# Hybrid block: gated FFNs around parallel differential attention and state-space mixer

A Trainium2 kernel in Tile, and a series of changes to it. Each change is traced through the code, then its result is given.

The kernel keeps the 272-token activation transposed in `hT` and streams 1024-column weight tiles through `load_raw` and `split`, which cut each into a rounded `hi` and a remainder `lo` so that float32r matmuls recover near-float32 products in five "acc" PSUM tiles. Around the projections, smaller work (norms, convolution, state-space scan, rope, attention heads) waits in the queue `bg`; `step` traces it between weight tiles against a credit of `STEP` = 1.5, capped at 3, and `need` forces a labelled step. Scratch tiles share tags: 8 "t" slots, 14 "u" slots and 3 "ps" banks, each granted at the first write in code order. Tile derives the waits between engines from the data, and `pe` and `close_run` additionally pin some TensorE instructions to program order. The queue therefore decides where a step stands in the code, and with it the place of its tiles in every tag.

## The inputs

The reference program's inputs, by name, type and shape:

~~~text
x: float32 [1, 256, 2048]
meta_tokens: float32 [16, 2048]
ffn1_norm: float32 [1, 2048]
ffn1_w_gate: float32 [1, 2048, 5632]
ffn1_w_up: float32 [1, 2048, 5632]
ffn1_w_down: float32 [1, 5632, 2048]
mix_norm: float32 [1, 2048]
w_in: float32 [1, 2048, 5648]
q_norm: float32 [1, 64]
k_norm: float32 [1, 64]
lambda_q1: float32 [1, 64]
lambda_k1: float32 [1, 64]
lambda_q2: float32 [1, 64]
lambda_k2: float32 [1, 64]
attn_out_norm: float32 [1, 128]
conv_w: float32 [1, 4, 1536]
conv_b: float32 [1, 1536]
dt_bias: float32 [1, 16]
a_log: float32 [1, 16]
d_skip: float32 [1, 16]
ssd_norm: float32 [1, 1024]
w_out: float32 [1, 2048, 2048]
ffn2_norm: float32 [1, 2048]
ffn2_w_gate: float32 [1, 2048, 5632]
ffn2_w_up: float32 [1, 2048, 5632]
ffn2_w_down: float32 [1, 5632, 2048]
~~~

## The kernel

This version passes the check below.

~~~python
import math
from collections import deque
from contextlib import ExitStack
import concourse.bass as bass
import concourse.tile as tile
from concourse import mybir
from concourse._compat import with_exitstack
F32 = mybir.dt.float32
F32R = mybir.dt.float32r
BF16 = mybir.dt.bfloat16
I32 = mybir.dt.int32
AF = mybir.ActivationFunctionType
ALU = mybir.AluOpType
AX = mybir.AxisListType
P = 128
D = 2048
KC = D // P
SEQ = 256
META = 16
T = SEQ + META
CHUNK = 64
DFF = 5632
NF = DFF // P
SWEEPS = ((0, 24), (24, NF))
EPS = 1e-6
ROOT_MAX = 1.8446743e19
NH = 8
HD = 64
NSH = 16
LAM_INIT = 0.8 - 0.6 * math.exp(-0.3 * 0)
ROPE_THETA = 500000.0
ROT = 16
RAW_BUFS = 5
HL_BUFS = 4
STEP = 1.5
WARM = 12
C_ID, C_Z, C_TRI, C_COS, C_SIN, C_SCAN, C_N = 0, 128, 160, 288, 560, 832, 1104
R_MIX, R_F2, R_SSD, R_CW, R_CB, R_AN, R_QN, R_KN, R_DS, R_DT, R_AL, R_LAM, R_N = (
    0, 16, 32, 40, 88, 100, 101, 102, 103, 111, 127, 143, 399)
OQ, OK, OV, OZ, OX = 0, 1024, 2048, 3072, 4096
def _plan():
    plan = []
    def add(name, k0, k1, col, kk=2, cols=512):
        plan.extend((name, k * P, kk, col, cols) for k in range(k0, k1, kk))
    def ffn(i):
        for fa, fb in SWEEPS:
            for f in range(fa, fb, 4):
                add(f"ffn{i}_w_gate", 0, KC, f * P)
                add(f"ffn{i}_w_up", 0, KC, f * P)
            for dg in range(4):
                add(f"ffn{i}_w_down", fa, fb, dg * 512)
    ffn(1)
    for g in range(3):
        add("w_in", 0, KC, OX + g * 512)
    for o in (OZ, OK, OQ, OV):
        add("w_in", 0, KC, o)
        add("w_in", 0, KC, o + 512)
    for k0 in (8, 0):
        for dg in range(4):
            add("w_out", k0, k0 + 8, dg * 512)
    ffn(2)
    return plan
TT = ((0, P), (P, P), (2 * P, T - 2 * P))
@with_exitstack
def hymba_block(ctx: ExitStack, tc: tile.TileContext, h0, pars, consts, dtw, wts, out):
    nc = tc.nc
    cp = ctx.enter_context(tc.tile_pool(name="cp", bufs=1))
    wp = ctx.enter_context(tc.tile_pool(name="wp", bufs=3))
    up = ctx.enter_context(tc.tile_pool(name="up", bufs=14))
    sp = ctx.enter_context(tc.tile_pool(name="sp", bufs=2))
    acc_pool = ctx.enter_context(tc.tile_pool(name="acc", bufs=5, space=bass.MemoryType.PSUM))
    ps_pool = ctx.enter_context(tc.tile_pool(name="ps", bufs=3, space=bass.MemoryType.PSUM))
    dp = ctx.enter_context(tc.tile_pool(name="dp", bufs=1, space=bass.MemoryType.DRAM))
    uid = [0]
    def nm(s):
        uid[0] += 1
        return f"{s}_{uid[0]}"
    n_acc = [0]
    def acc_tile():
        n_acc[0] += 1
        return acc_pool.tile([P, 512], F32, tag=f"acc{n_acc[0] % 5}", name=nm("acc"), bufs=1)
    def ps_tile():
        return ps_pool.tile([P, 512], F32, tag="ps", name=nm("ps"))
    def slot(shape, dt=F32):
        return up.tile(shape, dt, tag="u", name=nm("u"))
    class Lazy(dict):
        def __init__(self, shape, dt=F32):
            self.args = shape, dt
        def __missing__(self, i):
            self[i] = slot(*self.args)
            return self[i]
    def tmp(tag, shape, bufs=2, dt=F32):
        return sp.tile(shape, dt, tag=tag, name=nm(tag), bufs=bufs)
    def row_tmp(n=T, m=P):
        return tmp("t", [P, T + 4], 8)[0:m, 0:n]
    def bc(ap, shape):
        return ap.to_broadcast(shape)
    plan = [(kk, cols) for _, _, kk, _, cols in _plan()]
    W = {"raw": 0, "split": 0, "use": 0, "ahead": 1, "raws": {}, "tiles": {}}
    def load_raw(upto):
        while W["raw"] < min(upto, len(plan)):
            i = W["raw"]
            kk, cols = plan[i]
            raw = wp.tile([P, kk, cols], F32, tag="raw", name=nm("raw"), bufs=RAW_BUFS)
            nc.sync.dma_start(raw, wts[i].rearrange("p (k c) -> p k c", k=kk))
            W["raws"][W["raw"]] = raw
            W["raw"] += 1
    def split(upto):
        while W["split"] < min(upto, len(plan)):
            i = W["split"]
            load_raw(i + 1)
            raw = W["raws"].pop(i)
            kk, cols = plan[i]
            hi = wp.tile([P, kk, cols], F32R, tag="hi", name=nm("hi"), bufs=HL_BUFS)
            nc.scalar.copy(hi, raw)
            lo = wp.tile([P, kk, cols], F32R, tag="lo", name=nm("lo"), bufs=HL_BUFS)
            nc.vector.tensor_tensor(lo, raw, hi.bitcast(F32), ALU.subtract)
            W["tiles"][i] = hi, lo
            W["split"] += 1
    def wtile():
        i = W["use"]
        W["use"] += 1
        load_raw(i + RAW_BUFS)
        split(i + 1 + W["ahead"])
        return W["tiles"].pop(i)
    bg = deque()
    nop = lambda: None
    done = set()
    credit = [0.0]
    def later(cost, fn, *args, label=None):
        bg.append((cost, lambda: fn(*args), label))
    def later_first(cost, fn, *args):
        bg.appendleft((cost, lambda: fn(*args), None))
    def run_one():
        cost, fn, label = bg.popleft()
        fn()
        if label:
            done.add(label)
        return cost
    def step():
        credit[0] = min(credit[0] + STEP, 2 * STEP)
        while bg and credit[0] > 0:
            credit[0] -= run_one()
    def need(label):
        while label not in done:
            run_one()
    def mm3(ps, st_hi, st_lo, mv_hi, mv_lo, first, last):
        close_run(nc.tensor.matmul(ps, st_hi, mv_hi, start=first, stop=False))
        nc.tensor.matmul(ps, st_hi, mv_lo, start=False, stop=False)
        nc.tensor.matmul(ps, st_lo, mv_hi, start=False, stop=last)
    def mm2(ps, st_hi, st_lo, mv, first, last):
        close_run(nc.tensor.matmul(ps, st_hi, mv, start=first, stop=False))
        nc.tensor.matmul(ps[:, SEQ:2 * SEQ], st_lo, mv[:, 0, :], start=False, stop=last)
    run_open = [False]
    def pe(ins):
        tc.keep_in_program_order(ins)
        run_open[0] = True
    def close_run(ins):
        if run_open[0]:
            tc.keep_in_program_order(ins)
            run_open[0] = False
    def project(t0):
        accs = [acc_tile() for _ in range(4)]
        for kt in range(KC // 2):
            hi, lo = wtile()
            for c in range(4):
                for k in range(2):
                    kc = 2 * kt + k
                    w = hi[:, k, c * P:(c + 1) * P], lo[:, k, c * P:(c + 1) * P]
                    if t0:
                        mm2(accs[c], *w, y[:, kc, :, t0:T], kc == 0, kc == KC - 1)
                    else:
                        mm3(accs[c][:, 0:T], *w, yh[:, kc, :], yl[:, kc, :], kc == 0, kc == KC - 1)
            step()
        return accs if t0 else [a[:, 0:T] for a in accs]
    def join(dst, ps):
        nc.scalar.copy(dst, ps[:, SEQ:2 * SEQ])
        nc.vector.tensor_tensor(dst, ps[:, 0:SEQ], dst, ALU.add)
    ones = cp.tile([P, P], F32, name="ones")
    nc.vector.memset(ones, 1.0)
    hx = cp.tile([P, KC + KC * T], F32, name="hx")
    pf1 = hx[:, 0:KC]
    hflat = hx[:, KC:]
    hT = hflat.rearrange("p (k t) -> p k t", k=KC)
    for i in range(KC // 2):
        a, b_ = (KC + 2 * T * i) * (i > 0), KC + 2 * T * (i + 1)
        nc.sync.dma_start(hx[:, a:b_], h0[:, a:b_])
        load_raw(min(i + 1, RAW_BUFS))
    cst = cp.tile([P, C_TRI], F32, name="cst")
    nc.gpsimd.dma_start(cst, consts[:, 0:C_TRI])
    ident = cst[:, C_ID:C_ID + P]
    zsel = cst[:, C_Z:C_Z + 32]
    pcol = cp.tile([P, R_N], F32, name="pcol")
    nc.gpsimd.dma_start(pcol, pars)
    dsk = pcol[:, R_DS:R_DS + 8]
    lam_in = pcol[:, R_LAM:R_N].rearrange("p (i d) -> p i d", i=4)
    warm = ps_tile()
    for _ in range(WARM):
        nc.tensor.matmul(warm[:, 0:P], ones, ones, start=True, stop=True)
    wcol = cp.tile([P, 1], F32, name="wcol")
    nc.scalar.copy(wcol, ones[:, 0:1])
    def pc(i):
        return pcol[:, i:i + 1]
    y = cp.tile([P, KC, 2, T], F32R, name="y")
    yh, yl = y[:, :, 0, :], y[:, :, 1, :]
    ssq = cp.tile([P, T], F32, name="ssq")
    rm = cp.tile([P, T], F32, name="rm")
    def new_y(kc, wcol, t0, sums):
        h = hT[:, kc, t0:T]
        nc.scalar.activation(yh[:, kc, t0:T], h, AF.Copy, scale=pc(wcol + kc))
        nc.vector.scalar_tensor_tensor(yl[:, kc, t0:T], h, pc(wcol + kc), yh[:, kc, t0:T].bitcast(F32),
                                       ALU.mult, ALU.subtract)
        if sums and kc == 0:
            nc.scalar.activation(ssq[:, t0:T], h, AF.Square)
        elif sums:
            q = row_tmp(T - t0)
            nc.scalar.activation(q, h, AF.Square)
            nc.vector.tensor_tensor(ssq[:, t0:T], ssq[:, t0:T], q, ALU.add)
    def rsqrt(v, s, r):
        nc.vector.tensor_scalar(s.bitcast(I32), v.bitcast(I32), 1, None, ALU.logical_shift_right)
        nc.vector.tensor_scalar(r.bitcast(I32), s.bitcast(I32), -1.0, 1597463007.0, ALU.mult, ALU.add)
        nc.vector.tensor_scalar(v, v, -0.5, None, ALU.mult)
        for _ in range(3):
            nc.vector.tensor_tensor(s, r, v, ALU.mult)
            nc.vector.tensor_tensor(s, s, r, ALU.mult)
            nc.vector.scalar_tensor_tensor(r, s, 1.5, r, ALU.add, ALU.mult)
    def rstd_of(v, width, r):
        nc.vector.tensor_scalar(v, v, 1.0 / width, EPS, ALU.mult, ALU.add)
        rsqrt(v, tmp("rc", [P, 5])[:, 0:v.shape[1]], r)
    def spread(r, spans, dst, label=None, own=False):
        ds = []
        for i, (t0, n) in enumerate(spans):
            d = (tmp("zd", [P, P], 2) if own else row_tmp(P, P))[0:n, 0:n]
            nc.vector.tensor_scalar(d, ident[0:n, 0:n], r[0:n, i:i + 1], None, ALU.mult)
            ds.append(d)
        def finish():
            ps = ps_tile()
            for d, (t0, n) in zip(ds, spans):
                nc.tensor.matmul(ps[:, t0:t0 + n], ones[0:n, :], d, start=True, stop=True)
            nc.scalar.copy(dst, ps[:, 0:dst.shape[1]])
        bg.appendleft((0.7, finish, label))
        bg.appendleft((1.5, nop, None))
    def col_sums(s, spans, v):
        ps = ps_tile()
        for i, (t0, n) in enumerate(spans):
            nc.tensor.matmul(ps[0:n, 2 * i:2 * i + 2], s[:, t0:t0 + n], ones[:, 0:2], start=True, stop=True)
        for i, (t0, n) in enumerate(spans):
            nc.vector.tensor_copy(v[0:n, i:i + 1], ps[0:n, 2 * i:2 * i + 1])
    def y_piece(i):
        for kc in (2 * i, 2 * i + 1):
            h, w = hT[:, kc, :], pf1[:, kc:kc + 1]
            nc.scalar.activation(yh[:, kc, :], h, AF.Copy, scale=w)
            nc.vector.scalar_tensor_tensor(yl[:, kc, :], h, w, yh[:, kc, :].bitcast(F32), ALU.mult, ALU.subtract)
    def square(kc):
        if kc == 0:
            tc.keep_in_program_order(nc.scalar.activation(ssq, hT[:, kc, :], AF.Square))
        else:
            q = row_tmp()
            tc.keep_in_program_order(nc.scalar.activation(q, hT[:, kc, :], AF.Square))
            nc.vector.tensor_tensor(ssq, ssq, q, ALU.add)
    rmv, rmc = (cp.tile([P, 5], F32, name=n) for n in ("rmv", "rmc"))
    def norm_a(spans):
        nc.vector.memset(rmv, 1.0)
        col_sums(ssq, spans, rmv)
    def norm_b():
        rstd_of(rmv, float(D), rmc)
    ZT = ((0, P), (P, P))
    y_piece(0)
    y_piece(1)
    for i in range(2, KC // 2):
        later(1.5, y_piece, i)
    for kc in range(0, KC, 4):
        later(1.5, lambda kc=kc: [square(k) for k in range(kc, kc + 4)])
    later(1.5, nop)
    later(1.5, norm_a, TT)
    later(1.5, norm_b)
    later(1.5, lambda: spread(rmc, TT, rm, "rm1"))
    def ffn(t0, evac):
        n = T - t0
        for si, (fa, fb) in enumerate(SWEEPS):
            gs = []
            for f in range(fa, fb, 4):
                pg = project(t0)
                sg = slot([P, 4, n])
                early = W["ahead"] == 1
                W["ahead"] = HL_BUFS - 1
                if t0:
                    for c in range(4):
                        join(sg[:, c, :], pg[c])
                        pg[c] = sg[:, c, :]
                for c in range(4):
                    if early:
                        nc.scalar.copy(sg[:, c, :], pg[c])
                    else:
                        nc.vector.tensor_tensor(sg[:, c, :], pg[c], rm[:, t0:T], ALU.mult)
                        nc.scalar.activation(sg[:, c, :], sg[:, c, :], AF.Silu)
                pu = project(t0)
                if early:
                    need("rm1")
                    for c in range(4):
                        nc.vector.tensor_tensor(sg[:, c, :], sg[:, c, :], rm, ALU.mult)
                        nc.scalar.activation(sg[:, c, :], sg[:, c, :], AF.Silu)
                gh, gl = slot([P, 4, n], F32R), slot([P, 4, n], F32R)
                if t0:
                    us = [row_tmp(SEQ) for _ in range(4)]
                    for c in range(4):
                        join(us[c], pu[c])
                    pu = us
                for c in range(4):
                    nc.vector.tensor_tensor(sg[:, c, :], pu[c], sg[:, c, :], ALU.mult)
                    nc.scalar.copy(gh[:, c, :], sg[:, c, :])
                    nc.vector.tensor_tensor(gl[:, c, :], sg[:, c, :], gh[:, c, :].bitcast(F32), ALU.subtract)
                gs.append((gh, gl))
            evac(si, fa, fb, gs)
    def evac1(si, fa, fb, gs):
        for dg in range(4):
            accs = [acc_tile() for _ in range(4)]
            for f in range(fa, fb, 2):
                hi, lo = wtile()
                gh, gl = gs[(f - fa) // 4]
                for c in range(4):
                    for k in range(2):
                        j = (f - fa) % 4 + k
                        mm3(accs[c][:, 0:T], hi[:, k, c * P:(c + 1) * P], lo[:, k, c * P:(c + 1) * P],
                            gh[:, j, :], gl[:, j, :], f + k == fa, f + k == fb - 1)
            ts = []
            for c in range(4):
                t = row_tmp()
                nc.vector.scalar_tensor_tensor(t, accs[c][:, 0:T], 0.5, rm, ALU.mult, ALU.mult)
                ts.append(t)
            for c in range(4):
                kc = dg * 4 + c
                nc.vector.tensor_tensor(hT[:, kc, :], hT[:, kc, :], ts[c], ALU.add)
                if si == 1:
                    new_y(kc, R_MIX, 0, True)
    ffn(0, evac1)
    mc = slot([P, C_N - C_TRI])
    nc.gpsimd.dma_start(mc, consts[:, C_TRI:C_N])
    tri = mc[:, 0:P]
    cos_t = mc[:, C_COS - C_TRI:C_COS - C_TRI + T]
    sin_t = mc[:, C_SIN - C_TRI:C_SIN - C_TRI + T]
    scan_m = mc[0:NSH, C_SCAN - C_TRI:C_SCAN - C_TRI + T]
    def small(name, n=1):
        return cp.tile([P, n], F32, name=name)
    ls, nlam, il, leps, lthr, an8 = small("ls", 2), small("nlam"), small("il"), small("leps"), small("lthr"), small("an8")
    ea = small("ea", NSH)
    lamv = small("lamv", 2)
    shuf = [i ^ 8 for i in range(32)]
    def small_params():
        lp = lam_in[:, 0::2, :]
        tc.keep_in_program_order(nc.vector.tensor_tensor(lp, lp, lam_in[:, 1::2, :], ALU.mult))
        nc.vector.reduce_sum(ls, lp, axis=AX.X)
        nc.scalar.activation(ls, ls, AF.Exp)
        tc.keep_in_program_order(nc.scalar.activation(ea, pcol[:, R_AL:R_AL + NSH], AF.Exp))
        nc.vector.tensor_tensor(nlam, ls[:, 0:1], ls[:, 1:2], ALU.subtract)
        nc.vector.tensor_scalar(nlam, nlam, LAM_INIT, -1.0, ALU.add, ALU.mult)
        nc.vector.scalar_tensor_tensor(il, nlam, -1.0, nlam, ALU.mult, ALU.max)
        nc.vector.tensor_scalar(il, il, 1.0, None, ALU.max)
        nc.vector.reciprocal(il, il)
        nc.vector.tensor_tensor(nlam, nlam, il, ALU.mult)
        nc.vector.tensor_copy(lamv[:, 0:1], il)
        nc.vector.tensor_copy(lamv[:, 1:2], nlam)
        nc.vector.tensor_scalar(leps, il, il, EPS, ALU.mult, ALU.mult)
        nc.vector.tensor_scalar(leps, leps, 1e-37, None, ALU.max)
        nc.vector.tensor_scalar(lthr, il, ROOT_MAX, None, ALU.mult)
        nc.vector.tensor_tensor(lthr, lthr, lthr, ALU.mult)
        tc.keep_in_program_order(nc.vector.tensor_scalar(an8, pc(R_AN), 1.0 - LAM_INIT, None, ALU.mult))
    later(1.5, nop)
    later(1.0, norm_a, TT + ((META, P), (META + P, P)))
    later(1.0, norm_b)
    later(0.7, lambda: spread(rmc, TT, rm, "rm"))
    later(1.0, small_params)
    st = {"A": {}}
    dcol = cp.tile([P, 3, NSH], F32, name="dcol")
    dacol = cp.tile([P, 3, NSH], F32, name="dacol")
    a64 = cp.tile([NSH, T], F32, name="a64")
    brow = cp.tile([P, T], F32, name="brow")
    bcol = cp.tile([P, 3, P], F32, name="bcol")
    nc.gpsimd.memset(bcol[:, 2, :], 0.0)
    ends = [META - 1 + CHUNK * i for i in range(5)]
    def dt_1():
        ps = ps_tile()
        for i, (t0, n) in enumerate(TT):
            nc.tensor.transpose(ps[0:n, i * P:(i + 1) * P], dt_r[:, t0:t0 + n], ident)
        nc.vector.memset(dcol, 0.0)
        for i, (t0, n) in enumerate(TT):
            part = ps[0:n, i * P:(i + 1) * P].rearrange("p (q h) -> p h q", q=4)[:, 0:NSH, :]
            nc.vector.reduce_sum(dcol[0:n, i, :], part, axis=AX.X)
            nc.vector.tensor_tensor(dcol[0:n, i, :], dcol[0:n, i, :], pcol[0:n, R_DT:R_DT + NSH], ALU.add)
    def dt_2():
        sh = [P, 3, NSH]
        e, m, q = tmp("de", sh, 1), tmp("dm", sh, 1), tmp("dq", sh, 1)
        v = dcol
        nc.vector.scalar_tensor_tensor(e, v, -1.0, v, ALU.mult, ALU.max)
        nc.scalar.activation(e, e, AF.Exp, scale=-1.0)
        nc.vector.tensor_scalar(m, e, 2.0, None, ALU.add)
        nc.vector.reciprocal(m, m)
        nc.vector.tensor_tensor(e, e, m, ALU.mult)
        nc.vector.tensor_tensor(m, e, e, ALU.mult)
        nc.vector.tensor_scalar(v, v, 0.0, None, ALU.max)
        nc.vector.tensor_scalar(q, m, 1.0 / 15.0, None, ALU.mult)
        for k in (13.0, 11.0, 9.0, 7.0, 5.0, 3.0):
            nc.vector.scalar_tensor_tensor(q, q, 1.0 / k, m, ALU.add, ALU.mult)
        nc.vector.scalar_tensor_tensor(q, q, 1.0, e, ALU.add, ALU.mult)
        nc.vector.scalar_tensor_tensor(v, q, 2.0, v, ALU.mult, ALU.add)
        nc.vector.scalar_tensor_tensor(dacol, v, -1.0, bc(ea.unsqueeze(1), sh), ALU.mult, ALU.mult)
    def dt_3():
        ps = ps_tile()
        for i, (t0, n) in enumerate(TT):
            nc.tensor.transpose(ps[0:NSH, t0:t0 + n], dacol[0:n, i, :], ident[0:n, 0:n])
        nc.vector.tensor_tensor_scan(a64, scan_m, ps[0:NSH, 0:T], 0.0, ALU.mult, ALU.add)
        a_d = dp.tile([NSH, SEQ], F32, name="a_d")
        nc.gpsimd.dma_start(a_d, a64[:, META:T])
        st["a_d"] = a_d
    def dt_4():
        r, na = row_tmp(T, NSH), row_tmp(T, NSH)
        nc.vector.tensor_scalar(r[:, 0:META], a64[:, 0:META], -1.0, a64[:, 15:16], ALU.mult, ALU.add)
        for c in range(1, 4):
            lo_ = META + (c - 1) * CHUNK
            nc.vector.tensor_scalar(r[:, lo_:lo_ + CHUNK], a64[:, lo_:lo_ + CHUNK], -1.0,
                                    a64[:, ends[c]:ends[c] + 1], ALU.mult, ALU.add)
        nc.vector.tensor_scalar(na, a64, -1.0, None, ALU.mult)
        nc.gpsimd.memset(brow, -1e30)
        for c in range(1, 5):
            row = brow[32 * (c - 1):32 * (c - 1) + NSH, :]
            s0 = META + (c - 1) * CHUNK
            nc.vector.tensor_copy(row[:, s0:s0 + CHUNK], na[:, s0:s0 + CHUNK])
            if c > 1:
                s00 = s0 - CHUNK
                e = a64[:, ends[c - 1]:ends[c - 1] + 1]
                prev = brow[32 * (c - 2):32 * (c - 2) + NSH, :]
                nc.vector.tensor_scalar(row[:, 0:s00], prev[:, 0:s00], e, None, ALU.add)
                nc.vector.tensor_copy(row[:, s00:s0], r[:, s00:s0])
            else:
                nc.vector.tensor_copy(row[:, 0:s0], r[:, 0:s0])
    def dt_5():
        ps = ps_tile()
        for i, (t0, n) in enumerate(TT):
            nc.tensor.transpose(ps[0:n, i * P:(i + 1) * P], brow[:, t0:t0 + n], ident)
        nc.scalar.copy(bcol[:, 0:2, :].rearrange("p a b -> p (a b)"), ps[:, 0:2 * P])
        nc.scalar.copy(bcol[0:16, 2, :], ps[0:16, 2 * P:3 * P])
    def load_A(q):
        t = slot([P, 4, SEQ])
        nc.gpsimd.dma_start(t, st["a_d"][4 * q:4 * q + 4, :].partition_broadcast(P))
        st["A"][q] = t
    wdt = row_tmp(KC * NSH + 16)
    dt_r = row_tmp()
    def dt_w():
        nc.gpsimd.dma_start(wdt, dtw)
        w = wdt[:, 0:KC * NSH].rearrange("p (k h) -> p k h", h=NSH)
        nc.vector.tensor_tensor(w, w, bc(pcol[:, R_MIX:R_MIX + KC].unsqueeze(2), [P, KC, NSH]), ALU.mult)
    def dt_mm():
        ps = ps_tile()
        for kc in range(KC):
            i = kc % 4
            nc.tensor.matmul(ps[32 * i:32 * i + 32, 0:T], wdt[:, kc * NSH:kc * NSH + 32], hT[:, kc, :],
                             start=kc < 4, stop=kc >= KC - 4)
        nc.vector.tensor_tensor(dt_r, ps[:, 0:T], rm, ALU.mult)
    dt_w()
    later(1.0, dt_mm)
    later(0.7, dt_1)
    later(2.0, dt_2)
    later(0.7, nop)
    later(0.7, dt_3)
    later(2.0, dt_4)
    later(0.7, dt_5)
    xs = Lazy([P, 4, T])
    def conv_a(ps):
        xp = tmp("t", [P, T + 4], 8)
        nc.gpsimd.memset(xp[:, 0:3], 0.0)
        nc.vector.tensor_tensor(xp[:, 3:3 + T], ps, rm, ALU.mult)
        return xp
    def conv_b_(xp, ch):
        c = row_tmp()
        nc.scalar.activation(c, xp[:, 0:T], AF.Copy, scale=pc(R_CW + ch))
        for k in range(1, 4):
            nc.vector.scalar_tensor_tensor(c, xp[:, k:k + T], pc(R_CW + 12 * k + ch), c, ALU.mult, ALU.add)
        nc.scalar.activation(xs[ch // 4][:, ch % 4, :], c, AF.Silu, bias=pc(R_CB + ch))
    for g in range(3):
        pj = project(0)
        need("rm")
        xps = [conv_a(p) for p in pj]
        for c in range(4):
            later(1.35, conv_b_, xps[c], 4 * g + c, label=f"conv{4 * g + c}")
    Xd = Lazy([P, 1024])
    later(0.1, lambda: nc.gpsimd.memset(Xd[2], 0.0))
    def x_step(c):
        ps = ps_tile()
        src = xs[c // 4][:, c % 4, :]
        for i, (t0, n) in enumerate(TT):
            nc.tensor.transpose(ps[0:n, i * P:(i + 1) * P], src[:, t0:t0 + n], ident)
        for i, (t0, n) in enumerate(TT):
            nc.vector.tensor_tensor(Xd[i][0:n, c * P:(c + 1) * P].rearrange("p (h e) -> p h e", h=2),
                                    ps[0:n, i * P:(i + 1) * P].rearrange("p (h e) -> p h e", h=2),
                                    bc(dcol[0:n, i, 2 * c:2 * c + 2].unsqueeze(2), [n, 2, 64]), ALU.mult)
    S = [cp.tile([P, 416], F32, name=f"S_{g}") for g in range(2)]
    def cb_step(g):
        B, C = xs[2][:, g, :], xs[2][:, 2 + g, :]
        ps = ps_tile()
        nc.tensor.matmul(ps[:, 0:256], B[:, 0:P], C[:, META:T], start=True, stop=True)
        nc.tensor.matmul(ps[:, 256:400], B[:, P:2 * P], C[:, P:T], start=True, stop=True)
        nc.tensor.matmul(ps[0:16, 400:416], B[:, 2 * P:T], C[:, 2 * P:T], start=True, stop=True)
        nc.gpsimd.memset(S[g][:, 400:416], 0.0)
        nc.scalar.copy(S[g][:, 0:400], ps[:, 0:400])
        nc.vector.tensor_tensor(S[g][:, 0:P - META], ps[:, 0:P - META], tri[:, META:P], ALU.mult)
        nc.vector.tensor_tensor(S[g][:, 256:384], ps[:, 256:384], tri, ALU.mult)
        nc.vector.tensor_tensor(S[g][0:16, 400:416], ps[0:16, 400:416], tri[0:16, 0:16], ALU.mult)
    es = {}
    def ssd_exp(c):
        for h in (2 * c, 2 * c + 1):
            A = st["A"][h // 4][:, h % 4, :]
            def b(i, n, ch):
                return bcol[0:n, i, 32 * (ch - 1) + h:32 * (ch - 1) + h + 1]
            e = tmp("se", [P, 416], 4)
            for i, n, ch, o, l, k in ((0, P, 1, 0, 0, 64), (0, P, 2, 64, 64, 64), (1, P, 2, 256, 112, 16),
                                      (1, P, 3, 272, 128, 64), (1, P, 4, 336, 192, 64), (2, P, 4, 400, 240, 16)):
                nc.vector.tensor_scalar(e[0:n, o:o + k], A[0:n, l:l + k], b(i, n, ch), 0.0, ALU.add, ALU.min)
            for ch in (3, 4):
                l = (ch - 1) * CHUNK
                nc.scalar.activation(e[:, l:l + CHUNK], A[:, l:l + CHUNK], AF.Exp, bias=b(0, P, ch))
            nc.scalar.activation(e[:, 0:P], e[:, 0:P], AF.Exp)
            nc.scalar.activation(e[:, 256:416], e[:, 256:416], AF.Exp)
            nc.vector.tensor_tensor(e, e, S[h // 8], ALU.mult)
            es[h] = e
    def ssd_mm(c):
        py = ps_tile()
        for i, n, o, l in ((0, P, 0, 0), (1, P, 256, 112), (2, P, 400, 240)):
            for j in range(2):
                h = 2 * c + j
                nc.tensor.matmul(py[j * 64:(j + 1) * 64, l:SEQ], Xd[i][0:n, h * 64:(h + 1) * 64],
                                 es[h][0:n, o:o + SEQ - l], start=i == 0, stop=i == 2)
        y = xs[c // 4][:, c % 4, META:T]
        nc.vector.scalar_tensor_tensor(y, y, dsk[:, c:c + 1], py[:, 0:SEQ], ALU.mult, ALU.add)
    later(0.7, cb_step, 0)
    later(0.7, cb_step, 1)
    for c in range(8):
        later(0.6, x_step, c)
    later(0.1, lambda: (load_A(0), load_A(1)))
    kT = Lazy([P, 4, T])
    qz0, qz1 = Lazy([P, 4, SEQ]), Lazy([P, 4, SEQ])
    def qk_evac(pj, g, dst, wi):
        sqs = []
        if wi == 0:
            for s in range(2):
                nc.gpsimd.memset(dst[s][g][(1 - s) * HD:(2 - s) * HD, :, :], 0.0)
            ts = [row_tmp(SEQ) for _ in range(4)]
            for c in range(4):
                join(ts[c], pj[c])
            pj = ts
        for c in range(4):
            p = pj[c]
            sq = row_tmp(p.shape[1])
            nc.scalar.activation(sq, p, AF.Square)
            if wi == 0:
                nc.scalar.activation(dst[0][g][0:HD, c, :], p[0:HD, :], AF.Copy, scale=pc(R_QN)[0:HD])
                nc.vector.tensor_scalar(dst[1][g][HD:P, c, :], p[HD:P, :], pc(R_QN)[HD:P], None, ALU.mult)
            else:
                nc.vector.tensor_scalar(dst[0][g][:, c, :], p, pc(R_KN), None, ALU.mult)
            sqs.append(sq)
        return sqs
    def qk_stat(sqs):
        ps = ps_tile()
        n = sqs[0].shape[1]
        for c, sq in enumerate(sqs):
            nc.tensor.matmul(ps[32 * c:32 * c + 32, 0:n], zsel, sq, start=True, stop=True)
        rows = row_tmp(n)
        nc.scalar.copy(rows, ps[:, 0:n])
        return rows
    def qk_turn(rows, g, spans, stat):
        ps = ps_tile()
        for i, (t0, n) in enumerate(spans):
            nc.tensor.transpose(ps[0:n, i * P:(i + 1) * P], rows[:, t0:t0 + n], ident)
        for i, (t0, n) in enumerate(spans):
            nc.vector.tensor_copy(stat[0:n, i, 8 * g:8 * g + 8].rearrange("p (h s) -> p h s", s=2),
                                  ps[0:n, i * P:(i + 1) * P].rearrange("p (h s) -> p h s", s=32)[:, :, 0:2])
    def rope_in(dst, g, n):
        d = dp.tile([2, ROT, 4, T], F32, name=nm("rope"))
        a = row_tmp(n)
        for half in range(2):
            nc.gpsimd.dma_start(d[half][:, :, 0:n], dst[half][g][half * HD:half * HD + ROT, :, :])
        for half in range(2):
            nc.gpsimd.dma_start(a[half * HD:(half + 1) * HD, :],
                                d[half].rearrange("r c t -> c r t")[:, :, 0:n])
        return a
    def rope(a, dst, g, t0):
        n = T - t0
        b_ = row_tmp(n)
        nc.vector.stream_shuffle(b_, a, shuf)
        nc.vector.tensor_tensor(b_, b_, sin_t[:, t0:T], ALU.mult)
        nc.vector.tensor_tensor(a, a, cos_t[:, t0:T], ALU.mult)
        nc.vector.tensor_tensor(a, a, b_, ALU.add)
        d = dp.tile([P, T], F32, name=nm("roped"))
        nc.gpsimd.dma_start(d[:, 0:n], a)
        for half in range(2):
            nc.gpsimd.dma_start(dst[half][g][half * HD:half * HD + ROT, :, :],
                                d[half * HD:(half + 1) * HD, 0:n].rearrange("(c r) t -> r c t", c=4))
    kst, qst = cp.tile([P, 3, 16], F32, name="kst"), cp.tile([P, 2, 16], F32, name="qst")
    rq = cp.tile([P, 2, 16], F32, name="rq")
    def head_rstd(stat, r, cols, scale):
        k = len(cols)
        s_ = tmp("hs", [P, 3, 16], 1)[:, 0:k, :]
        for i, c in enumerate(cols):
            nc.vector.tensor_scalar(stat[:, i, :], stat[:, i, :], rmc[:, c:c + 1], rmc[:, c:c + 1], ALU.mult, ALU.mult)
        nc.vector.tensor_scalar(stat, stat, 1.0 / HD, EPS, ALU.mult, ALU.add)
        rsqrt(stat, s_, r)
        for i, c in enumerate(cols):
            nc.vector.tensor_scalar(r[:, i, :], r[:, i, :], rmc[:, c:c + 1], scale, ALU.mult, ALU.mult)
    def k_rstd():
        r = tmp("kr", [P, 3, 16], 1)
        head_rstd(kst, r, (0, 1, 2), 1.0)
        st["kr"] = r
    def k_rows():
        ps = ps_tile()
        for i, (t0, n) in enumerate(TT):
            nc.tensor.transpose(ps[0:16, t0:t0 + n], st["kr"][0:n, i, :], ident[0:n, 0:n])
        rows = row_tmp(T, 16)
        nc.scalar.copy(rows, ps[0:16, 0:T])
        d = dp.tile([16, T], F32, name="k_d")
        nc.gpsimd.dma_start(d, rows)
        for g in range(2):
            t = slot([P, 4, T])
            for half in range(2):
                nc.gpsimd.dma_start(
                    t[half * HD:(half + 1) * HD, :, :],
                    d.rearrange("(h two) t -> two h t", two=2)[half, 4 * g:4 * g + 4, :].partition_broadcast(HD))
            st["kb", g] = t
    def k_scale(g):
        nc.vector.tensor_tensor(kT[g], kT[g], st["kb", g], ALU.mult)
    ws, wT = {}, {}
    def scores(h, j):
        kw = 144 if j == 0 else T
        w = tmp("sw", [P, 2, T], 3)
        mx, sm = tmp("mx", [P, 2]), tmp("sm", [P, 2], 3)
        if j == 0:
            both = ps_tile()[:, 0:2 * kw].rearrange("p (s k) -> p s k", s=2)
            pss = [both[:, s, :] for s in range(2)]
        else:
            pss = [ps_tile()[:, 0:kw] for _ in range(2)]
        for s in range(2):
            pe(nc.tensor.matmul(pss[s], (qz0, qz1)[s][h // 4][:, h % 4, j * P:(j + 1) * P], kT[h // 4][:, h % 4, 0:kw],
                                start=True, stop=True))
        if j == 0:
            nc.vector.memset(both[0:64, :, kw - 64:kw], -1e30)
            nc.vector.reduce_max(mx, both, axis=AX.X)
        else:
            for s in range(2):
                nc.vector.memset(pss[s][0:64, kw - 64:kw], -1e30)
                nc.vector.reduce_max(mx[:, s:s + 1], pss[s], axis=AX.X)
        nc.vector.scalar_tensor_tensor(mx, mx, -1.0, rq[:, j, 2 * h:2 * h + 2], ALU.mult, ALU.mult)
        for s in range(2):
            nc.scalar.activation(w[:, s, 0:kw], pss[s], AF.Exp, bias=mx[:, s:s + 1],
                                 scale=rq[:, j, 2 * h + s:2 * h + s + 1], accum_out=sm[:, s:s + 1])
        nc.vector.reciprocal(sm, sm)
        nc.vector.tensor_tensor(sm, sm, lamv, ALU.mult)
        nc.scalar.activation(w[:, 1, 0:kw], w[:, 1, 0:kw], AF.Copy, scale=sm[:, 1:2])
        nc.vector.scalar_tensor_tensor(w[:, 0, 0:kw], w[:, 0, 0:kw], sm[:, 0:1], w[:, 1, 0:kw], ALU.mult, ALU.add)
        ws[h, j] = w
    wts_ = [[cp.tile([P, 256 + P * j], F32, name=f"wt{j}{i}") for i in range(2)] for j in range(2)]
    for t in wts_[0] + wts_[1]:
        nc.gpsimd.memset(t[:, -P:], 0.0)
    def turn(h, j):
        w = ws.pop((h, j))
        pt = ps_tile()
        n = 1 + j
        t = wts_[j][h % 2]
        for i in range(n):
            pe(nc.tensor.transpose(pt[:, i * P:(i + 1) * P], w[:, 0, i * P:(i + 1) * P], ident))
        pe(nc.tensor.transpose(pt[0:16, n * P:(n + 1) * P], w[:, 0, n * P:n * P + 16], ident))
        nc.scalar.copy(t[:, 0:n * P], pt[:, 0:n * P])
        nc.scalar.copy(t[0:16, n * P:(n + 1) * P], pt[0:16, n * P:(n + 1) * P])
        wT[h, j] = t
    V = Lazy([P, 1024])
    def v_zero():
        nc.gpsimd.memset(V[2], 0.0)
    def v_copy(pj):
        ts = []
        for c in range(4):
            t = row_tmp()
            nc.scalar.copy(t, pj[c])
            ts.append(t)
        return ts
    def v_turn(t, ch):
        ps = ps_tile()
        for i, (t0, n) in enumerate(TT):
            pe(nc.tensor.transpose(ps[0:n, i * P:(i + 1) * P], t[:, t0:t0 + n], ident))
        for i, (t0, n) in enumerate(TT):
            nc.scalar.activation(V[i][0:n, ch * P:(ch + 1) * P], ps[0:n, i * P:(i + 1) * P], AF.Copy,
                                 scale=rmc[0:n, i:i + 1])
    O = Lazy([P, 2, 4, P])
    osq = cp.tile([P, 2, 2, 4], F32, name="osq")
    orr = cp.tile([P, 8], F32, name="orr")
    ofin = cp.tile([P, 8], F32, name="ofin")
    def values(h):
        ps = ps_tile()
        v = slice(h * P, (h + 1) * P)
        t0, t1 = wT.pop((h, 0)), wT.pop((h, 1))
        pe(nc.tensor.matmul(ps[:, 0:P], t0[:, 0:P], V[0][:, v], start=True, stop=False))
        pe(nc.tensor.matmul(ps[:, 0:P], t0[:, P:2 * P], V[1][:, v], start=False, stop=True))
        pe(nc.tensor.matmul(ps[:, P:2 * P], t1[:, 0:P], V[0][:, v], start=True, stop=False))
        pe(nc.tensor.matmul(ps[:, P:2 * P], t1[:, P:2 * P], V[1][:, v], start=False, stop=False))
        pe(nc.tensor.matmul(ps[:, P:2 * P], t1[:, 2 * P:3 * P], V[2][:, v], start=False, stop=True))
        g, c = h // 4, h % 4
        for j in range(2):
            sq = row_tmp(P)
            nc.scalar.activation(sq, ps[:, j * P:(j + 1) * P], AF.Square, accum_out=osq[:, g, j, c:c + 1])
        nc.scalar.copy(O[g][:, :, c, :], ps[:, 0:2 * P].rearrange("p (j v) -> p j v", j=2))
    def o_norm(g):
        f = osq[:, g].rearrange("p a b -> p (a b)")
        nc.vector.tensor_scalar(ofin, f, lthr, None, ALU.is_le)
        nc.vector.tensor_scalar(f, f, 1.0 / P, leps, ALU.mult, ALU.add)
        rsqrt(f, tmp("os", [P, 8], 1), orr)
        nc.vector.tensor_tensor(orr, orr, ofin, ALU.mult)
        for j in range(2):
            for c in range(4):
                nc.scalar.activation(O[g][:, j, c, :], O[g][:, j, c, :], AF.Copy, scale=orr[:, 4 * j + c:4 * j + c + 1])
    oo = Lazy([P, 2, 2, SEQ], F32R)
    def o_turn(h):
        ps = ps_tile()
        g, c = h // 4, h % 4
        for j in range(2):
            pe(nc.tensor.transpose(ps[:, j * P:(j + 1) * P], O[g][:, j, c, :], ident))
        a, b_ = oo[h // 2][:, h % 2, 0, :], oo[h // 2][:, h % 2, 1, :]
        nc.scalar.activation(a, ps[:, 0:SEQ], AF.Copy, scale=an8)
        nc.vector.scalar_tensor_tensor(b_, ps[:, 0:SEQ], an8, a.bitcast(F32), ALU.mult, ALU.subtract)
    def run(*fns):
        for fn in fns:
            fn()
    def attend(g, ts):
        vt = [lambda c=c: v_turn(ts[c], 4 * g + c) for c in range(4)]
        if g == 1:
            later(0.6, run, *vt[0:3])
            later(0.2, run, vt[3])
        for h in range(4 * g, 4 * g + 4 + 2 * g):
            for j in range(2):
                fns = []
                if h < 8:
                    fns.append(lambda h=h, j=j: scores(h, j))
                if 1 <= h < 9:
                    fns.append(lambda h=h, j=j: turn(h - 1, j))
                if j == 0 and h >= 2:
                    fns.append(lambda h=h: values(h - 2))
                if h == 0:
                    fns += vt[0:2] if j == 0 else vt[2:3]
                if h == 1 and j == 0:
                    fns += vt[3:4]
                if fns:
                    later(1.45 if h < 8 else 0.5, run, *fns)
            if h in (5, 9):
                later(2.0, o_norm, h // 8)
                for p in range(2):
                    o = 4 * (h // 8) + 2 * p
                    later(0.9, run, lambda o=o: o_turn(o), lambda o=o: o_turn(o + 1), label=f"o{o + 1}")
    zz = Lazy([P, 2, 2, SEQ], F32R)
    zss = cp.tile([P, SEQ], F32, name="zss")
    zs = Lazy([P, 4, SEQ])
    def z_a(ch):
        t = zs[ch // 4][:, ch % 4, :]
        nc.vector.tensor_tensor(t, t, rm[:, META:T], ALU.mult)
        nc.scalar.activation(t, t, AF.Silu)
    def z_b(ch):
        t = zs[ch // 4][:, ch % 4, :]
        nc.vector.tensor_tensor(t, t, xs[ch // 4][:, ch % 4, META:T], ALU.mult)
        zz[ch // 2]
        if ch == 0:
            nc.scalar.activation(zss, t, AF.Square)
        else:
            q = xs[ch // 4][:, ch % 4, META:T]
            nc.scalar.activation(q, t, AF.Square)
            nc.vector.tensor_tensor(zss, zss, q, ALU.add)
    rz = cp.tile([P, SEQ], F32, name="rz")
    zv, zr = small("zv", 2), small("zr", 2)
    def z_norm():
        col_sums(zss, ZT, zv)
        rstd_of(zv, 1024.0, zr)
    def z_c(ch):
        t = zs[ch // 4][:, ch % 4, :]
        nc.vector.tensor_tensor(t, t, rz, ALU.mult)
        a, b_ = zz[ch // 2][:, ch % 2, 0, :], zz[ch // 2][:, ch % 2, 1, :]
        nc.scalar.activation(a, t, AF.Copy, scale=pc(R_SSD + ch))
        nc.vector.scalar_tensor_tensor(b_, t, pc(R_SSD + ch), a.bitcast(F32), ALU.mult, ALU.subtract)
    for g in range(2):
        pj = project(META)
        for c in range(4):
            join(zs[g][:, c, :], pj[c])
        for c in range(4):
            z_a(4 * g + c)
    later(2.4, ssd_exp, 0)
    for c in range(8):
        if c < 7:
            later(2.4, ssd_exp, c + 1)
        later(0.45, ssd_mm, c, label=f"ssd{c}")
        if c % 2 and c // 2 + 2 < 4:
            later(0.0, load_A, c // 2 + 2)
    for c in range(8):
        later(0.8, z_b, c)
    nc.vector.memset(kst, 1.0)
    for dst, stat, spans, t0, wi in (((kT, kT), kst, TT, 0, 1), ((qz0, qz1), qst, ZT, META, 0)):
        for g in range(2):
            pj = project(t0)
            if t0 and g:
                need("z7")
            sqs = qk_evac(pj, g, dst, wi)
            a = rope_in(dst, g, T - t0)
            later(1.0, nop)
            later(0.7, lambda sqs=sqs, g=g, spans=spans, stat=stat: later_first(0.7, qk_turn, qk_stat(sqs), g, spans, stat))
            later(1.5, rope, a, dst, g, t0)
        if t0 == 0:
            later(1.0, k_rstd)
            later(0.3, nop)
            later(0.7, k_rows)
            later(1.2, k_scale, 0)
            later(1.2, k_scale, 1)
            later(1.0, z_norm)
            later(0.5, lambda: spread(zr, ZT, rz, own=True))
            for c in range(8):
                later(0.7, z_c, c, label=f"z{c}")
        else:
            later(1.0, head_rstd, qst, rq, (3, 4), HD ** -0.5)
    for g in range(2):
        pj = project(0)
        need("z7")
        if g == 0:
            v_zero()
        attend(g, v_copy(pj))
    def w_out_part(src):
        accs = [acc_tile() for _ in range(4)]
        for kt in range(4):
            hi, lo = wtile()
            for c in range(4):
                for k in range(2):
                    i = 2 * kt + k
                    mm2(accs[c], hi[:, k, c * P:(c + 1) * P], lo[:, k, c * P:(c + 1) * P],
                        src[i // 2][:, i % 2], i == 0, i == 7)
            step()
        return accs
    for dg in range(4):
        accs = w_out_part(zz)
        for c in range(4):
            h = hT[:, 4 * dg + c, META:T]
            for k in range(2):
                nc.vector.tensor_tensor(h, h, accs[c][:, k * SEQ:(k + 1) * SEQ], ALU.add)
    need("o7")
    for dg in range(4):
        accs = w_out_part(oo)
        for c in range(4):
            h = hT[:, 4 * dg + c, META:T]
            for k in range(2):
                nc.vector.tensor_tensor(h, h, accs[c][:, k * SEQ:(k + 1) * SEQ], ALU.add)
        for c in range(4):
            new_y(4 * dg + c, R_F2, META, False)
    htok = [hflat[:, 4 * T * i:4 * T * i + 2 * 512].rearrange("p (j d) -> p j d", j=2) for i in range(4)]
    hsum = cp.tile([P, 2, 4], F32, name="hsum")
    r2v, r2c = small("r2v", 2), small("r2c", 2)
    def turn_back(dg):
        pss = [ps_tile() for _ in range(2)]
        for j in range(2):
            for c in range(4):
                nc.tensor.transpose(pss[j][:, c * P:(c + 1) * P],
                                    hT[:, 4 * dg + c, META + j * P:META + (j + 1) * P], ident)
        for j in range(2):
            nc.scalar.copy(htok[dg][:, j, :], pss[j])
            sq = tmp("sw", [P, 2, T], 3).rearrange("p a b -> p (a b)")[:, 0:512]
            nc.scalar.activation(sq, pss[j], AF.Square, accum_out=hsum[:, j, dg:dg + 1])
    def r2_step():
        nc.vector.reduce_sum(r2v, hsum, axis=AX.X)
        rstd_of(r2v, float(D), r2c)
        spread(r2c, ZT, rm[:, META:T])
        nc.vector.tensor_scalar(r2c, r2c, 0.5, None, ALU.mult)
    for dg in range(4):
        later(1.5, turn_back, dg)
    later(1.5, r2_step)
    of = out.rearrange("b (j p) d -> p (b j) d", p=P)
    def evac2(si, fa, fb, gs):
        for dg in range(4):
            accs = [acc_tile() for _ in range(2)]
            for f in range(fa, fb, 2):
                hi, lo = wtile()
                gh, gl = gs[(f - fa) // 4]
                for j in range(2):
                    for k in range(2):
                        i = (f - fa) % 4 + k
                        a, b_ = gh[:, i, j * P:(j + 1) * P], gl[:, i, j * P:(j + 1) * P]
                        first, last = f + k == fa, f + k == fb - 1
                        nc.tensor.matmul(accs[j], a, hi[:, k, :], start=first, stop=False)
                        nc.tensor.matmul(accs[j], b_, hi[:, k, :], start=False, stop=False)
                        nc.tensor.matmul(accs[j], a, lo[:, k, :], start=False, stop=last)
            for j in range(2):
                h = htok[dg][:, j, :]
                nc.vector.scalar_tensor_tensor(h, accs[j], r2c[:, j:j + 1], h, ALU.mult, ALU.add)
                if si == 1:
                    nc.scalar.dma_start(of[:, j, dg * 512:(dg + 1) * 512], h)
    ffn(META, evac2)
def _constants():
    import numpy as np
    c = np.zeros((P, C_N), np.float32)
    c[:, C_ID:C_ID + P] = np.eye(P, dtype=np.float32)
    c[:, C_TRI:C_TRI + P] = np.triu(np.ones((P, P), np.float32))
    inv = np.power(np.float32(ROPE_THETA), -np.arange(0, ROT, 2, dtype=np.float32) / np.float32(ROT))
    ang = (np.arange(T, dtype=np.float32)[:, None] * inv[None, :]).astype(np.float32)
    cs, sn = np.cos(ang).astype(np.float32).T, np.sin(ang).astype(np.float32).T
    for o in range(0, P, ROT):
        c[o:o + 8, C_COS:C_COS + T] = cs
        c[o + 8:o + 16, C_COS:C_COS + T] = cs
        c[o:o + 8, C_SIN:C_SIN + T] = -sn
        c[o + 8:o + 16, C_SIN:C_SIN + T] = sn
    c[0:HD, C_Z] = 1.0
    c[HD:P, C_Z + 1] = 1.0
    c[:, C_SCAN:C_SCAN + T] = 1.0
    c[:, [C_SCAN + t for t in range(0, T) if t == 0 or (t >= META and (t - META) % CHUNK == 0)]] = 0.0
    return c
def _layout(inputs):
    import numpy as np
    def cols(name):
        v = np.asarray(inputs[name]).reshape(-1, P)
        return v.T
    def rows(name):
        v = np.asarray(inputs[name]).reshape(1, -1)
        return np.broadcast_to(v, (P, v.size))
    def halves(name):
        return np.concatenate([np.asarray(inputs[name]).reshape(-1, 1)] * 2)
    h = np.concatenate([np.asarray(inputs["meta_tokens"]), np.asarray(inputs["x"])[0]])
    h = h.T.reshape(KC, P, T).transpose(1, 0, 2).reshape(P, KC * T)
    skip = np.repeat(np.asarray(inputs["d_skip"]).reshape(8, 2).T, HD, axis=0)
    weights = {n: np.asarray(inputs[n])[0] for n in ("ffn1_w_gate", "ffn1_w_up", "ffn1_w_down", "w_in", "w_out",
                                                    "ffn2_w_gate", "ffn2_w_up", "ffn2_w_down")}
    plan = _plan()
    wts = np.empty((len(plan), P, 1024), np.float32)
    for t, (name, k, kk, c, n) in zip(wts, plan):
        t.reshape(P, kk, n)[:] = weights[name][k:k + kk * P, c:c + n].reshape(kk, P, n).transpose(1, 0, 2)
    dtw = weights["w_in"][:, 5632:].reshape(KC, P, NSH).transpose(1, 0, 2).reshape(P, KC * NSH)
    return {
        "h0": np.concatenate([cols("ffn1_norm"), h], axis=1),
        "pars": np.concatenate(
            [cols("mix_norm"), cols("ffn2_norm"), cols("ssd_norm"), cols("conv_w"), cols("conv_b"),
             cols("attn_out_norm"), halves("q_norm"), halves("k_norm"), skip, rows("dt_bias"), rows("a_log"),
             rows("lambda_q1"), rows("lambda_k1"), rows("lambda_q2"), rows("lambda_k2")], axis=1),
        "consts": _constants(),
        "dtw": np.concatenate([dtw, np.zeros((P, 16), np.float32)], axis=1),
        "wts": wts,
    }
_OUTS = [((1, SEQ, D), 'float32')]
def kernel(**inputs):
    import numpy as _np
    import concourse.bacc as _bacc
    import concourse.tile as _tile
    from concourse import mybir as _mybir
    from concourse.bass_utils import run_bass_kernel_spmd as _run
    nc = _bacc.Bacc("TRN2", target_bir_lowering=False, num_devices=1)
    given = _layout(inputs)
    arrays, args = {}, []
    for name, a in given.items():
        a = _np.ascontiguousarray(a)
        arrays[f"in_{name}_dram"] = a
        args.append(nc.dram_tensor(f"in_{name}_dram", a.shape, _mybir.dt.from_np(a.dtype), kind="ExternalInput").ap())
    for i, (shape, dtype) in enumerate(_OUTS):
        dt = _mybir.dt.from_np(_np.dtype(dtype))
        args.append(nc.dram_tensor(f"out_{i}_dram", shape, dt, kind="ExternalOutput").ap())
    with _tile.TileContext(nc) as tc:
        hymba_block(tc, *args)
    r = _run(nc, [arrays], core_ids=[0])
    got = tuple(r.results[0][f"out_{i}_dram"] for i in range(len(_OUTS)))
    return got[0]
~~~

## The check

Each version is built for the chip and then run in the instruction-level simulator with its race detector on. The run must end, and the outputs must be finite and agree with the reference within bounds. A version can fail by a data race (a PSUM bank conflict among them), a semaphore race, a deadlock, NaN or inf, wrong values, a read of memory that it has not written, or a refusal by the build. The simulator fills memory that was never written with NaN and refuses most reads of bytes that still belong to an earlier tile. Tile gives a tile its slot at its first write; tiles of one tag take their slots in the order in which the code first writes them, while other ready work may be reordered; a deadlock over slots is found when the kernel is built.

## Change 1, to the kernel above

~~~diff
--- before.py
+++ after.py
@@ -764,7 +764,7 @@
         if ch == 0:
             nc.scalar.activation(zss, t, AF.Square)
         else:
-            q = xs[ch // 4][:, ch % 4, META:T]
+            q = row_tmp(SEQ)
             nc.scalar.activation(q, t, AF.Square)
             nc.vector.tensor_tensor(zss, zss, q, ALU.add)
     rz = cp.tile([P, SEQ], F32, name="rz")
@@ -792,7 +792,12 @@
         if c % 2 and c // 2 + 2 < 4:
             later(0.0, load_A, c // 2 + 2)
     for c in range(8):
-        later(0.8, z_b, c)
+        later(0.7, z_b, c)
+    later(1.0, nop)
+    later(1.0, z_norm)
+    later(0.5, lambda: spread(zr, ZT, rz, own=True))
+    for c in range(8):
+        later(0.7, z_c, c, label=f"z{c}")
     nc.vector.memset(kst, 1.0)
     for dst, stat, spans, t0, wi in (((kT, kT), kst, TT, 0, 1), ((qz0, qz1), qst, ZT, META, 0)):
         for g in range(2):
@@ -810,10 +815,6 @@
             later(0.7, k_rows)
             later(1.2, k_scale, 0)
             later(1.2, k_scale, 1)
-            later(1.0, z_norm)
-            later(0.5, lambda: spread(zr, ZT, rz, own=True))
-            for c in range(8):
-                later(0.7, z_c, c, label=f"z{c}")
         else:
             later(1.0, head_rstd, qst, rq, (3, 4), HD ** -0.5)
     for g in range(2):
~~~

The change gives `z_b` a `row_tmp` for its square in place of the `xs` chunk, and moves `z_norm`, `spread` and the `z_c` steps from after `k_scale` to right after `z_b`. Two things are to be checked: whether `z_b`'s "t" tiles get slots while `sqs` and rope's `a` are held, and whether the "u" slots that `zz` takes at its first writes come free in the new order.

`z_b` 1 to 7 now each take `q = row_tmp(SEQ)`, one of 8 "t" slots. Credit is 3 when the K projections begin, so their 16 steps trace work starting below 3 + 15 × 1.5 = 25.5. The `ssd` steps end at 22.8 and `z_b` costs 0.7, so `z_b` 0 to 3 precede the second K `qk_evac` and 4 to 7 follow it. At that call the first group's four `sq` and its `a` are held, three new `sq` fill the tag, and the fourth waits.

All those `sq` are freed by `qk_stat`, and `a` by `rope`, whose `b_` is a later "t" tile. `qk_stat` is queued behind `z_norm`, so its "ps" tile is first written after that of `col_sums`. `col_sums` reads `zss`, which needs the `q` of `z_b` 4 to 7, and these stand behind the fourth `sq`. The circle is closed.

Of 14 "u" slots, `mc`, two `zs`, two `kT` and four `zz` need nine once `Xd`, `A` and `xs` are read. The "u" tag holds; the build deadlocks over "t".

Verdict: it deadlocks.

Result: the version deadlocked.

~~~text
DeadlockException: Deadlock detected!
Tile t_1325_11000 (needed by I-11001, InstActivation from kernel.py::553) is waiting for a slot of tag 't' of pool 'sp' (bufs=8); all of that tag's slots are held by t_1270_10605, t_1272_10609, t_1273_10612, t_1274_10615, t_1276_10619, t_1321_10990, t_1323_10994, t_1324_10997.
Tile acc_1379_11293 (needed by I-11303, InstMatmult from kernel.py::152) is waiting for a slot of tag 'acc3' of pool 'acc' (bufs=1); all of that tag's slots are held by acc_1280_10627.
Tile acc_1380_11294 (needed by I-11307, InstMatmult from kernel.py::152) is waiting for a slot of tag 'acc4' of pool 'acc' (bufs=1); all of that tag's slots are held by acc_1328_11009.
[cut]
~~~

## Change 2, to the kernel above

~~~diff
--- before.py
+++ after.py
@@ -651,7 +651,8 @@
             nc.scalar.activation(w[:, s, 0:kw], pss[s], AF.Exp, bias=mx[:, s:s + 1],
                                  scale=rq[:, j, 2 * h + s:2 * h + s + 1], accum_out=sm[:, s:s + 1])
         nc.vector.reciprocal(sm, sm)
-        nc.vector.tensor_tensor(sm, sm, lamv, ALU.mult)
+        nc.vector.tensor_tensor(sm[:, 0:1], sm[:, 0:1], il, ALU.mult)
+        nc.vector.tensor_tensor(sm[:, 1:2], sm[:, 1:2], nlam, ALU.mult)
         nc.scalar.activation(w[:, 1, 0:kw], w[:, 1, 0:kw], AF.Copy, scale=sm[:, 1:2])
         nc.vector.scalar_tensor_tensor(w[:, 0, 0:kw], w[:, 0, 0:kw], sm[:, 0:1], w[:, 1, 0:kw], ALU.mult, ALU.add)
         ws[h, j] = w
@@ -664,8 +665,8 @@
         n = 1 + j
         t = wts_[j][h % 2]
         for i in range(n):
-            pe(nc.tensor.transpose(pt[:, i * P:(i + 1) * P], w[:, 0, i * P:(i + 1) * P], ident))
-        pe(nc.tensor.transpose(pt[0:16, n * P:(n + 1) * P], w[:, 0, n * P:n * P + 16], ident))
+            nc.tensor.transpose(pt[:, i * P:(i + 1) * P], w[:, 0, i * P:(i + 1) * P], ident)
+        nc.tensor.transpose(pt[0:16, n * P:(n + 1) * P], w[:, 0, n * P:n * P + 16], ident)
         nc.scalar.copy(t[:, 0:n * P], pt[:, 0:n * P])
         nc.scalar.copy(t[0:16, n * P:(n + 1) * P], pt[0:16, n * P:(n + 1) * P])
         wT[h, j] = t
~~~

The change makes `scores` scale the two columns of `sm` by `il` and `nlam` separately instead of by `lamv`, and issues `turn`'s transposes without `pe`. Two things are to be checked: whether `il` and `nlam` still hold the values copied into `lamv` when `scores` reads them, and whether the "ps" slots are freed in an order that the unpinned transposes and the pinned matmuls of `scores` and `values` can follow.

`small_params` last writes `il` in `nc.vector.reciprocal(il, il)` and `nlam` in `nc.vector.tensor_tensor(nlam, nlam, il, ALU.mult)`. The copies into `lamv` stand after both, and the lines below them only read `il`. Each is its own `cp` tile. `scores` is queued from `attend`, long after `small_params`, and its reads depend on those writes. Column 0 of `sm` is multiplied by `il` and column 1 by `nlam`, the same two products.

"ps" has 3 slots. `scores` writes one tile for `j == 0` and two for `j == 1`; `turn` and `values` write one each. Every reader of a tile stands in the function that wrote it, so the tile three places ahead has all its accesses earlier in the code. `turn(h - 1, j)` reads `w` from the previous head's `scores`, and its copies into `wts_[j][h % 2]` wait for `values(h - 3)`, traced in the previous head's steps. The pinned matmuls of `scores` and `values` follow code order too. Every one of these waits points backward in the code, so no circle closes.

Verdict: it passes the check.

Result: the version passed the check.

## Change 3, to the kernel above

~~~diff
--- before.py
+++ after.py
@@ -682,7 +682,7 @@
     def v_turn(t, ch):
         ps = ps_tile()
         for i, (t0, n) in enumerate(TT):
-            pe(nc.tensor.transpose(ps[0:n, i * P:(i + 1) * P], t[:, t0:t0 + n], ident))
+            nc.tensor.transpose(ps[0:n, i * P:(i + 1) * P], t[:, t0:t0 + n], ident)
         for i, (t0, n) in enumerate(TT):
             nc.scalar.activation(V[i][0:n, ch * P:(ch + 1) * P], ps[0:n, i * P:(i + 1) * P], AF.Copy,
                                  scale=rmc[0:n, i:i + 1])
@@ -694,11 +694,11 @@
         ps = ps_tile()
         v = slice(h * P, (h + 1) * P)
         t0, t1 = wT.pop((h, 0)), wT.pop((h, 1))
-        pe(nc.tensor.matmul(ps[:, 0:P], t0[:, 0:P], V[0][:, v], start=True, stop=False))
-        pe(nc.tensor.matmul(ps[:, 0:P], t0[:, P:2 * P], V[1][:, v], start=False, stop=True))
-        pe(nc.tensor.matmul(ps[:, P:2 * P], t1[:, 0:P], V[0][:, v], start=True, stop=False))
-        pe(nc.tensor.matmul(ps[:, P:2 * P], t1[:, P:2 * P], V[1][:, v], start=False, stop=False))
-        pe(nc.tensor.matmul(ps[:, P:2 * P], t1[:, 2 * P:3 * P], V[2][:, v], start=False, stop=True))
+        nc.tensor.matmul(ps[:, 0:P], t0[:, 0:P], V[0][:, v], start=True, stop=False)
+        nc.tensor.matmul(ps[:, 0:P], t0[:, P:2 * P], V[1][:, v], start=False, stop=True)
+        nc.tensor.matmul(ps[:, P:2 * P], t1[:, 0:P], V[0][:, v], start=True, stop=False)
+        nc.tensor.matmul(ps[:, P:2 * P], t1[:, P:2 * P], V[1][:, v], start=False, stop=False)
+        nc.tensor.matmul(ps[:, P:2 * P], t1[:, 2 * P:3 * P], V[2][:, v], start=False, stop=True)
         g, c = h // 4, h % 4
         for j in range(2):
             sq = row_tmp(P)
~~~

The change issues the transposes of `v_turn` and the five matmuls of `values` without `pe`, leaving `pe` on `scores`, `turn` and `o_turn`. Two things are to be checked: whether the first accumulation group in `values`' `ps` bank completes before the second group's `start=True` matmul, and whether "ps" slots are released in an order compatible with the instructions still pinned.

The five matmuls of `values` write one `ps` tile of 512 fp32 columns, a single 2 KiB bank: two into columns `0:P`, then three into `P:2 * P`. The Trainium skill's page "PSUM — Partial Sum Buffer" says that a `first_mm` matmul clears the written bits of the whole bank, so the second `start=True` must not overtake the matmul that reads `t0[:, P:2 * P]`. Tile keeps any two accesses to one bank of a tile in code order, disjoint columns included (two TensorE instructions by queue order only), so the five keep code order without `pe`. The page "TensorE: Matmul & The Clock Gate" says matmuls start and complete in program order, so the first group is complete before the clear.

"ps" has 3 slots. `v_turn` and `values` use one tile each, and its readers (the copies into `V`, or two `AF.Square` and the copy into `O`) stand in the same function. `scores` uses at most two, `turn` and `o_turn` one. The tile three places ahead is therefore finished by earlier code. `values` reads `V` and `wT` from earlier steps, and the pinned instructions follow code order, so these waits all point backward.

Verdict: it passes the check.

Result: the version passed the check.

## Change 4, to the kernel above

~~~diff
--- before.py
+++ after.py
@@ -792,7 +792,12 @@
         if c % 2 and c // 2 + 2 < 4:
             later(0.0, load_A, c // 2 + 2)
     for c in range(8):
-        later(0.8, z_b, c)
+        later(0.7, z_b, c)
+    later(1.0, nop)
+    later(1.0, z_norm)
+    later(0.5, lambda: spread(zr, ZT, rz))
+    for c in range(8):
+        later(0.7, z_c, c, label=f"z{c}")
     nc.vector.memset(kst, 1.0)
     for dst, stat, spans, t0, wi in (((kT, kT), kst, TT, 0, 1), ((qz0, qz1), qst, ZT, META, 0)):
         for g in range(2):
~~~

The change lowers the queued cost of `z_b` to 0.7 and adds `z_norm`, `spread` without `own`, and eight `z_c` steps after it, with the existing set after `k_scale` left in place. Two things are to be checked: whether the final `zz` equals the gated value normalised by `rz` a single time, and whether `spread`'s `row_tmp` tiles find "t" slots before their `finish` step has run.

`z_c` multiplies in place, `nc.vector.tensor_tensor(t, t, rz, ALU.mult)`, with `t` a chunk of `zs`, and then rewrites `zz`. The queue now holds two sets of eight, and the second `z_norm` derives the same `rz` from an unchanged `zss`. The second set ends at cost 60.2, below the 3 + 47 × 1.5 = 73.5 of the six K, Q and V projections, so both precede `w_out_part`. `zz` is scaled by `rz` twice, which gives wrong values in a run.

The build stops earlier. The K projections trace work starting below 25.5; the `ssd` steps end at 22.8, so only `z_b` 0 to 3 precede the second K `qk_evac`. The first group's four `sq` and `a` plus three new `sq` hold all 8 "t" slots, and the fourth `sq` waits. The `sq` are freed by `qk_stat`, whose "ps" tile follows `finish`'s in code order. `finish` reads `d` from `row_tmp(P, P)`, a "t" tile behind the fourth `sq`; `rope`, which frees `a`, needs `b_` behind it too. The circle is closed.

Verdict: it deadlocks.

Result: the version deadlocked.

~~~text
DeadlockException: Deadlock detected!
Tile t_1322_10997 (needed by I-10998, InstActivation from kernel.py::553) is waiting for a slot of tag 't' of pool 'sp' (bufs=8); all of that tag's slots are held by t_1270_10605, t_1272_10609, t_1273_10612, t_1274_10615, t_1276_10619, t_1318_10987, t_1320_10991, t_1321_10994.
Tile acc_1372_11286 (needed by I-11296, InstMatmult from kernel.py::152) is waiting for a slot of tag 'acc3' of pool 'acc' (bufs=1); all of that tag's slots are held by acc_1280_10627.
Tile acc_1373_11287 (needed by I-11300, InstMatmult from kernel.py::152) is waiting for a slot of tag 'acc4' of pool 'acc' (bufs=1); all of that tag's slots are held by acc_1325_11006.
[cut]
~~~
